# A change to a kernel

A Trainium2 kernel in raw Bass. Each change is traced through the code before it is run; then its result is given, and at the end why.

## The inputs

From the reference program:

~~~python
D_MODEL = 2048
BATCH = 1
SEQ = 256
DEPTH = 1
DEC_BATCH = 8
DEC_SEQ = 1
PAST_LEN = 2048
PAGE_SIZE = 128
N_MEM = 256
CHUNK = 128
GMLP_GROUPS = 6
GMLP_GROUP_DIM = 128
GMLP_WIDTH = GMLP_GROUPS * GMLP_GROUP_DIM
POOL_WINDOWS = (2, 4, 8, 16)
POOL_GROUPS = len(POOL_WINDOWS)
POOL_GROUP_DIM = 192
POOL_WIDTH = POOL_GROUPS * POOL_GROUP_DIM
POOL_STATE = max(POOL_WINDOWS) - 1
XA_HEADS = 4
XA_HEAD_DIM = 128
XA_WIDTH = XA_HEADS * XA_HEAD_DIM
N_BRANCHES = 3
IN_WIDTH = 2 * GMLP_WIDTH + POOL_WIDTH + XA_WIDTH + N_BRANCHES * D_MODEL
SPLITS = (GMLP_WIDTH, 2 * GMLP_WIDTH, 2 * GMLP_WIDTH + POOL_WIDTH,
          2 * GMLP_WIDTH + POOL_WIDTH + XA_WIDTH)
N_EXPERT_GROUPS = 4
EXPERTS_PER_GROUP = 8
N_EXPERTS = N_EXPERT_GROUPS * EXPERTS_PER_GROUP
TOP_K = 2
D_EXPERT = 512
EPS = 1e-6
kernel_name = "hybrid_gmlp_pool_memxattn_hmoe_step"
_drawn_inputs = setup_inputs
def setup_inputs(seed: int = 0) -> dict:
    key = jax.random.key(seed)
    ks = iter(jax.random.split(key, 48))
    f32 = jnp.float32
    def nrm(shape, scale):
        return jax.random.normal(next(ks), shape, f32) * scale
    def gain(shape):
        return 1.0 + 0.05 * jax.random.normal(next(ks), shape, f32)
    G, E = N_EXPERT_GROUPS, EXPERTS_PER_GROUP
    return {
        "x_prompt": nrm((BATCH, SEQ, D_MODEL), 1.0),
        "x_sample": nrm((DEC_BATCH, DEC_SEQ, D_MODEL), 1.0),
        "mem_prompt": nrm((BATCH, N_MEM, D_MODEL), 1.0),
        "cache_mem_k": nrm((DEPTH, DEC_BATCH, N_MEM, XA_HEADS, XA_HEAD_DIM), 1.0),
        "cache_mem_v": nrm((DEPTH, DEC_BATCH, N_MEM, XA_HEADS, XA_HEAD_DIM), 1.0),
        "state_pool": nrm((DEPTH, DEC_BATCH, POOL_STATE, POOL_WIDTH), 1.0),
        "g_mix": gain((DEPTH, D_MODEL)),
        "w_in": nrm((DEPTH, D_MODEL, IN_WIDTH), D_MODEL ** -0.5),
        "ln_v_g": gain((DEPTH, GMLP_WIDTH)),
        "ln_v_b": nrm((DEPTH, GMLP_WIDTH), 0.02),
        "w_s": nrm((DEPTH, GMLP_GROUPS, CHUNK, CHUNK), CHUNK ** -0.5),
        "b_s": gain((DEPTH, GMLP_GROUPS, CHUNK)),
        "w_pool": nrm((DEPTH, POOL_GROUPS, POOL_GROUP_DIM, POOL_GROUP_DIM), POOL_GROUP_DIM ** -0.5),
        "pool_scale": gain((DEPTH, POOL_WIDTH)),
        "g_mem": gain((DEPTH, D_MODEL)),
        "w_mkv": nrm((DEPTH, D_MODEL, 2 * XA_WIDTH), D_MODEL ** -0.5),
        "w_br_a": nrm((DEPTH, GMLP_WIDTH, D_MODEL), GMLP_WIDTH ** -0.5),
        "w_br_b": nrm((DEPTH, POOL_WIDTH, D_MODEL), POOL_WIDTH ** -0.5),
        "w_br_c": nrm((DEPTH, XA_WIDTH, D_MODEL), XA_WIDTH ** -0.5),
        "w_o": nrm((DEPTH, D_MODEL, D_MODEL), D_MODEL ** -0.5),
        "g_ffn": gain((DEPTH, D_MODEL)),
        "w_rg": nrm((DEPTH, D_MODEL, G), D_MODEL ** -0.5),
        "b_rg": nrm((DEPTH, G), 0.01),
        "w_re": nrm((DEPTH, G, D_MODEL, E), D_MODEL ** -0.5),
        "b_re": nrm((DEPTH, G, E), 0.01),
        "w_gate": nrm((DEPTH, G, E, D_MODEL, D_EXPERT), D_MODEL ** -0.5),
        "w_up": nrm((DEPTH, G, E, D_MODEL, D_EXPERT), D_MODEL ** -0.5),
        "w_down": nrm((DEPTH, G, E, D_EXPERT, D_MODEL), D_EXPERT ** -0.5),
        "g_final": gain((D_MODEL,)),
    }
def setup_inputs(seed=0):
    import zlib
    import numpy as np
    out = dict(_drawn_inputs(seed))
    spreads = {}
    factors = {'ln_v_b': 2.935, 'b_re': 8.39}
    for name, (base, spread) in spreads.items():
        noise = np.random.default_rng([zlib.crc32(name.encode()), seed]).standard_normal(out[name].shape)
        drawn = base * np.exp(spread * noise) if base else spread * noise
        out[name] = __import__('jax').numpy.asarray(drawn.astype(out[name].dtype))
    for name, factor in factors.items():
        out[name] = (out[name] * factor).astype(out[name].dtype)
    return out
~~~

## The kernel

This version passes the check below. Parts that the changes do not touch are left out, as marked.

~~~python
import concourse.bass as bass
from concourse import mybir
from contextlib import ExitStack
F32 = mybir.dt.float32
F32R = mybir.dt.float32r
I32 = mybir.dt.int32
ALU = mybir.AluOpType
ACT = mybir.ActivationFunctionType
AX = mybir.AxisListType
P = 128
D = 2048
KT = D // P
TP, TS = 256, 8
T = TP + TS
TILES = ((0, P), (P, P), (TP, TS))
# ... lines 16 to 31 left out
CHUNK = 4096
CC = CHUNK // KT
FAR = 10000.0
N_MKV, N_Z, N_GRP = 8, 22, 8
# ... lines 36 to 40 left out
Z_V, Z_Q, Z_P, Z_U, Z_G = 8, 14, 18, 24, 30
Z_O = Z_G + 6 * N_GRP
Z_END = Z_O + 16
# ... lines 44 to 78 left out
S0 = 32
ACC = ((0, P, 0, P), (0, P, P, P), (S0, S0 + TS, TP - S0, S0 + TS))
# ... lines 81 to 84 left out
def branch_kernel(nc, io, outs):
# ... lines 86 to 89 left out
    with ctx:
# ... lines 91 to 96 left out
        x_all = sb("x_all", 3 * D)
        trunk = sb("trunk", 3 * KT * T)
        side = sb("side", 17424)
        ident = sb("ident", P)
        small = sb("small", 304)
        npass_i = sb("npass_i", 1, I32)
        bank = [ctx.enter_context(nc.psum_tensor(f"bank{i}", [P, 512], F32)) for i in range(8)]
# ... lines 104 to 113 left out
        x = view(x_all, 0, 3, D)
# ... lines 115 to 117 left out
        x_rows = view(trunk, 0, 2, D)
        mem_rows = view(trunk, 2 * KT * T, 2, D)
        mem_squares = view(trunk, KT * T + 2 * BW, D)
# ... lines 121 to 125 left out
        xs_rows, squares = view(side, 0, D), view(side, D, D)
# ... lines 127 to 154 left out
        TW = TS * 33
        ppad = view(side, at, 2 * NH, TW)
        ppad_diag = view(side, at, 2 * NH, TS, 33)[:, :, :, 0]
# ... lines 158 to 162 left out
        qpad_diag = view(side, at, NH, TS, 33)[:, :, :, 0]
        qpad_flat = view(side, at, NH * TW)
        at += NH * TW
        ext = side[:, at:at + 768].rearrange("p (k b t) -> p k b t", k=GG, b=TS)
# ... lines 167 to 176 left out
        TRUNK0 = 4 * CHUNK + P + 3 * D
# ... lines 178 to 251 left out
        acc2 = view(trunk, CHUNK, 2, D)
        gfin = view(trunk, CHUNK + 2 * D, D)
        xgT = view(trunk, CHUNK + 3 * D, KT, P)
        P01 = trunk[:, CHUNK + 3 * D + KT * P:].rearrange("p (t e c) -> p t e c", t=3, e=EPR)
        P01f = view(trunk, CHUNK + 3 * D + KT * P, 3, P)
        hrow = x_all.rearrange("p (t j c) -> p t j c", t=3, j=KT)
        def acc(t, c0, c1):
            return acc2[:, t, c0:c1] if t < 2 else x[S0:S0 + TS, 2, c0:c1]
# ... lines 260 to 268 left out
        rm, rx, rh = view(small, 68, 2), view(small, 70, 3), view(small, 73, 3)
# ... lines 270 to 273 left out
        dg = view(small, 88, GG, TS)
        rc = view(small, 136, 4, 16)
        wsum = view(small, 200, TS)
# ... lines 277 to 287 left out
        z_ready, z_done = sem("z_ready"), sem("z_done")
# ... lines 289 to 299 left out
        sq_blk, h_var, h_sqrt, hsq_ready, rows_last, wr_ok = (
            sem("sq_blk"), sem("h_var"), sem("h_sqrt"), sem("hsq_ready"), sem("rows_last"), sem("wr_ok"))
# ... lines 302 to 313 left out
        half_full, acc2_in = sem("half_full"), sem("acc2_in")
# ... lines 315 to 329 left out
        def _(sp):
# ... lines 331 to 346 left out
            sp.dma_start(xs_rows[0:TS, :], x_sample[:, 0, :]).then_inc(x_in[1], 16)
# ... lines 348 to 418 left out
            sp.dma_start(gfin, g_final.rearrange("(o n) -> o n", o=1).to_broadcast([P, D])).then_inc(gfin_in, 16)
# ... lines 420 to 444 left out
            sp.dma_start(y_sample[:, 0, :], acc(2, 0, D)).then_inc(y_out, 16)
            sp.wait_ge(y_out, 80)
        @block.gpsimd
        def _(pool):
            nc.gpsimd.memset(ident[:, :], 0.0).then_inc(pool_chain, 1)
            pool.wait_ge(pool_chain, 1)
            nc.gpsimd.affine_select(out=ident[:, :], in_=ident[:, :], compare_op=ALU.not_equal, fill=1.0, base=0,
# ... lines 452 to 459 left out
            with nc.allow_non_contiguous_dma(reason="a few hundred words of per-channel constants"):
                pool.dma_start(pscale, pool_scale[0].rearrange("(k p) -> p k", p=P)).then_inc(const_in, 16)
                pool.dma_start(w00[0:TS, :], w_s_cols[0:1, :, 0].to_broadcast([TS, GG])).then_inc(const_in, 16)
# ... lines 463 to 469 left out
            pool.wait_ge(z_done, Z_V)
# ... lines 471 to 477 left out
            pool.wait_ge(z_done, Z_U)
# ... lines 479 to 482 left out
            pool.dma_start(new_gv[0, :, 0, :], vN[0:TS, 2, :]).then_inc(gv_out, 16)
# ... lines 484 to 521 left out
            pool.dma_start(x[S0:S0 + TS, 2, :], x[0:TS, 2, :]).then_inc(acc2_in, 16)
        @block.scalar
        def _(act):
# ... lines 525 to 547 left out
            def take_kv(n):
                next_hi(n)
                dst = kT[:, n, :] if n < NH else vC[:, n - NH, :]
                nc.scalar.activation(dst, take_z(n)[:, 0:NM], ACT.Copy).then_inc(z_done, 1)
# ... lines 552 to 577 left out
            row_sums(xs_rows[0:TS, :], TS, 4)
            nc.scalar.activation(rx, ssx, ACT.Sqrt, scale=1.0 / D, bias=eps_col).then_inc(x_sqrt, 1)
# ... lines 580 to 589 left out
            def row_squares(k):
                act.wait_ge(aux_ready, A_O + k + 1)
                ps = bank[2 + (A_O + k + TURN) % AUX]
                for t, (_, n) in enumerate(TILES):
                    nc.scalar.activation(sq_rows[0:n, t, :], ps[0:n, t * P:(t + 1) * P], ACT.Square, scale=D ** -0.5,
# ... lines 595 to 616 left out
            def take_v(n):
                next_hi(n)
                nc.scalar.activation(vT[:, n - Z_V, :], take_z(n)[:, 0:T], ACT.Gelu).then_inc(z_done, 1)
            def take_q(n):
                next_hi(n)
                nc.scalar.activation(qT[:, n - Z_Q, :], take_z(n)[:, 0:T], ACT.Copy).then_inc(z_done, 1)
            def take_p(n):
                next_hi(n)
                nc.scalar.activation(pT[:, n - Z_P, PAD:PAD + T], take_z(n)[:, 0:T], ACT.Copy).then_inc(z_done, 1)
            def take_u(n):
# ... lines 627 to 630 left out
                nc.scalar.activation(u_tmp[:, k % 3, :], take_z(n)[:, 0:T], ACT.Gelu).then_inc(z_done, 1)
# ... lines 632 to 638 left out
            nc.scalar.activation(rm, ssm, ACT.Sqrt, scale=1.0 / D, bias=eps_col).then_inc(mem_sqrt, 1)
# ... lines 640 to 663 left out
            def gate_unit(g, u):
# ... lines 665 to 668 left out
                if u < 6:
                    nc.scalar.activation(sg[:, u % 2, u // 2, :], bank[u % 2][:, 0:T], ACT.Sigmoid).then_inc(z_done, 1)
# ... lines 671 to 686 left out
            for k in range(KT):
                if k + 2 < KT:
                    split_hi(k % 2, raw_count(N_OUT + k + 2), (z_ready, Z_O + k + 1))
# ... lines 690 to 692 left out
            nc.scalar.activation(rh, ssh, ACT.Sqrt, bias=eps_col).then_inc(h_sqrt, 1)
# ... lines 694 to 696 left out
            nc.scalar.activation(x[0:TS, 2, D - P:D], ps[0:TS, 2 * P:3 * P], ACT.Copy)
            nc.scalar.activation(x[:, 0:2, D - P:D], ps[:, 0:2 * P].rearrange("p (t c) -> p t c", t=2),
# ... lines 699 to 708 left out
            with act.Fori(0, npass) as k:
                with act.Fori(0, ROUNDS) as r:
# ... lines 711 to 713 left out
                    for n in range(4):
# ... lines 715 to 720 left out
                        for t, (p0, p1, _, _) in enumerate(ACC):
# ... lines 722 to 726 left out
                            nc.scalar.activation(y[p0:p1, 3, :], acc(t, n * 512, (n + 1) * 512), ACT.Square,
                                                 scale=D ** -0.5, accum_out=ssh4[p0:p1, t, n:n + 1]).then_inc(sq_done, 1)
            act.wait_ge(f_var, 1)
            for t, (p0, p1, _, _) in enumerate(ACC):
                act.wait_ge(fin_ready, t + 1)
                nc.scalar.activation(y[p0:p1, t, :], bank[2 + t][p0:p1, :], ACT.Square, scale=D ** -0.5,
# ... lines 733 to 739 left out
            nc.scalar.activation(acc(2, 0, 1536), acc(2, 0, 1536), ACT.Copy, scale=rx[S0:S0 + TS, 2:3]).then_inc(ya_final, 1)
        @block.vector
        def _(dve):
# ... lines 743 to 754 left out
            V.memset(one_d, 1.0 / D).then_inc(pad_ok, 1)
# ... lines 756 to 770 left out
            def root_diag(root, i0, i1):
                link(V.reciprocal(r_all[:, i0:i1], r_all[:, i0:i1]))
                dve.wait_ge(id_ok, 1)
                for i in range(i0, i1):
                    V.tensor_scalar(diag[:, i, :], ident[:, :], r_all[:, i:i + 1], None, ALU.mult).then_inc(dg0_ready, 1)
# ... lines 776 to 818 left out
            V.tensor_tensor(dg[0:TS], ident[0:TS, 0:TS].unsqueeze(1).to_broadcast([TS, GG, TS]),
                            w00[0:TS, :].unsqueeze(2).to_broadcast([TS, GG, TS]), ALU.mult).then_inc(dg_ready, 1)
# ... lines 821 to 826 left out
            dve.wait_ge(z_done, NH)
# ... lines 828 to 834 left out
            for t, (_, n) in enumerate(TILES):
# ... lines 836 to 839 left out
            dve.wait_ge(z_done, Z_P)
            V.tensor_copy(qpad_diag, qT[:, :, TP:T]).then_inc(qp_ready, 1)
            link(V.memset(small[:, 82:88], 1.0))
            def ln_stats(t):
                n = TILES[t][1]
# ... lines 845 to 851 left out
            def ln_apply(t):
                n = TILES[t][1]
# ... lines 854 to 881 left out
            def per_token(ps, n):
                return ps[:, 0:n * 32].rearrange("p (h b) -> p h b", h=n)[:, :, 0:TS]
            def u_mult(k):
                dve.wait_ge(z_done, Z_U + k + 1)
# ... lines 886 to 943 left out
            dve.wait_ge(z_done, Z_U)
# ... lines 945 to 959 left out
            V.tensor_tensor(brT[:, 0:GG, TP:T], ps[:, 0:GG * TS].rearrange("p (g t) -> p g t", g=GG),
                            bs[:, :, 0:1].to_broadcast([P, GG, TS]), ALU.add).then_inc(aux_done, 1)
# ... lines 962 to 985 left out
            def merge(g, b):
                split_lo(N_Z + 8 + b, g)
                dve.wait_ge(z_done, g * 6 + (Z_G + 5 + b))
# ... lines 989 to 1012 left out
            def take_rows(k):
                ps = take(A_O + k)
                dve.wait_ge(sq_blk, 3 * (k + 1))
                cols = slice(k * P, (k + 1) * P)
                V.tensor_copy(x[0:TS, 2, cols], ps[0:TS, 2 * P:3 * P])
                V.tensor_copy(x[:, 0:2, cols], ps[:, 0:2 * P].rearrange("p (t c) -> p t c", t=2)).then_inc(aux_done, 1)
            dve.wait_ge(x_zero, 1)
            for k in range(KT):
                dve.wait_ge(xcol_in[k // 2 % 2], 16 * (k // 4 + 1))
                dve.wait_ge(z_ready, Z_O + k + 1)
                V.tensor_tensor(hcol[:, k % HRING, :], hcol[:, k % HRING, :], bank[k % 2][:, 0:T], ALU.add).then_inc(z_done, 1)
                if k == KT - 1:
                    dve.wait_ge(z_done, Z_O + KT)
                    V.tensor_tensor(h_squares, hcol[:, k % HRING, :], hcol[:, k % HRING, :], ALU.mult).then_inc(hsq_ready, 1)
                if k + 2 < KT:
                    split_lo(N_OUT + k + 2)
                if k < KT - 1:
                    take_rows(k)
                if k == KT - 2:
                    link(V.tensor_reduce(ss_part, ssk[:, :, 0:KT - 1], AX.X, ALU.add))
            dve.wait_ge(lg_ready, KT + 1)
            V.tensor_tensor(ssh, bank[7][:, 3 * LG:3 * LG + 3], ss_part, ALU.add).then_inc(h_var, 1)
            dve.wait_ge(router_in, 16 * 7)
            dve.wait_ge(tri_ok, 9)
            dve.wait_ge(h_sqrt, 1)
            link(V.reciprocal(rh, rh))
            for t in range(3):
                ins = V.scalar_tensor_tensor(out=lg[:, t, :], in0=bank[7][:, t * LG:(t + 1) * LG], scalar=rh[:, t:t + 1], in1=lgb,
                                             op0=ALU.mult, op1=ALU.add)
            link(ins)
            def over(a, n):
                return a.unsqueeze(2).to_broadcast([P, 3, n])
            def first_max(vals, n, m, eq, key, km, hot):
                link(V.tensor_reduce(m, vals, AX.X, ALU.max))
                link(V.tensor_tensor(eq, vals, over(m, n), ALU.is_equal))
                link(V.tensor_tensor(key, eq, rev[:, 0:n].unsqueeze(1).to_broadcast([P, 3, n]), ALU.mult))
                link(V.tensor_reduce(km, key, AX.X, ALU.max))
                link(V.tensor_tensor(hot, key, over(km, n), ALU.is_equal))
            gl = lg[:, :, 0:NG]
            gmax, km, gsum, m1, m2, dm, den, w1, w2 = r1[0], r1[1], r1[2], r1[3], r1[4], r1[5], r1[6], r1[7], r1[8]
            ohg = r4[1]
            first_max(gl, NG, gmax, r4[0], r4[2], km, ohg)
            V.tensor_tensor(r4[0], gl, over(gmax, NG), ALU.subtract).then_inc(lg_exp_in, 1)
            link(V.tensor_tensor(t32, lg[:, :, NG:36].rearrange("p t (g e) -> p t g e", g=NG),
                                 ohg.unsqueeze(3).to_broadcast([P, 3, NG, NE]), ALU.mult))
            esel, oh1, oh2, rank, e2, t8 = r8
            link(V.tensor_reduce(esel, t32.rearrange("p t g e -> p t e g"), AX.X, ALU.add))
            link(V.tensor_tensor(beats, esel.unsqueeze(2).to_broadcast([P, 3, NE, NE]),
                                 esel.unsqueeze(3).to_broadcast([P, 3, NE, NE]), ALU.is_ge))
            link(V.tensor_tensor(beats, beats, before_me.unsqueeze(1).to_broadcast([P, 3, NE, NE]), ALU.mult))
            link(V.tensor_tensor(duel, beats, beats.rearrange("p t i j -> p t j i"), ALU.subtract))
            link(V.tensor_reduce(rank, duel, AX.X, ALU.add))
            link(V.tensor_tensor(t8, rank, cut2.unsqueeze(1).to_broadcast([P, 3, NE]), ALU.is_lt))
            for p1, t0, t1 in ((P, 0, 2), (TS, 2, 3)):
                n = t1 - t0
                hot = ohg[0:p1, t0:t1].unsqueeze(3).to_broadcast([p1, n, NG, NE])
                V.tensor_tensor(sel[0:p1, t0:t1], hot, t8[0:p1, t0:t1].unsqueeze(2).to_broadcast([p1, n, NG, NE]),
                                ALU.mult).then_inc(sel_ready, 1)
            dve.wait_ge(sel_ready, 2)
            link(V.tensor_scalar(far, self_, -FAR, FAR, ALU.mult, ALU.add))
            link(V.tensor_tensor(oh1, rank, cut1.unsqueeze(1).to_broadcast([P, 3, NE]), ALU.is_lt))
            link(V.tensor_tensor(oh2, t8, oh1, ALU.subtract))
            link(V.tensor_tensor(e2, oh1, esel, ALU.mult))
            link(V.tensor_reduce(m1, e2, AX.X, ALU.add))
            link(V.tensor_tensor(e2, oh2, esel, ALU.mult))
            dve.wait_ge(rows_last, 1)
            dve.nop().then_inc(aux_done, 1)
            ps = take(A_POS)
            link(V.tensor_tensor(pos[:, :, 0:NX], far, ps[:, 0:96].rearrange("p (t x) -> p t x", t=3), ALU.add))
            def slot_hot(e0, count):
                V.tensor_tensor(P01, pos[:, :, e0].unsqueeze(3).to_broadcast([P, 3, EPR, CAP]),
                                cidx.unsqueeze(1).unsqueeze(1).to_broadcast([P, 3, EPR, CAP]), ALU.is_equal).then_inc(p_step, 1)
                dve.wait_ge(p_step, count)
            def slot_weights(e0):
                V.tensor_tensor(Pw, P01, combx[:, :, e0].unsqueeze(3).to_broadcast([P, 3, EPR, CAP]), ALU.mult).then_inc(p_ready, 1)
            slot_hot(slice(0, EPR), 1)
            link(V.tensor_reduce(m2, e2, AX.X, ALU.add))
            V.tensor_tensor(dm, m2, m1, ALU.subtract).then_inc(lg_exp_in, 1)
            link(V.tensor_reduce(npf[:, 0:1], ps[:, 96:128], AX.X, ALU.max))
            link(V.tensor_scalar(thr2, thr, npf[:, 0:1], None, ALU.is_lt))
            V.tensor_reduce(npf[:, 1:2], thr2, AX.X, ALU.add).then_inc(aux_done, 1)
            dve.wait_ge(aux_done, A_POS + 1)
# ... lines 1095 to 1101 stand in the diff
            take_gather(0, 0, 0)
            dve.wait_ge(lg_exp, 2)
            link(V.tensor_reduce(gsum, r4[0], AX.X, ALU.add))
            link(V.tensor_scalar(den, dm, 1.0, None, ALU.add))
            link(V.tensor_tensor(den, den, gsum, ALU.mult))
            link(V.reciprocal(w1, den))
            link(V.tensor_tensor(w2, w1, dm, ALU.mult))
            link(V.tensor_tensor(e2, oh2, over(w2, NE), ALU.mult))
            link(V.tensor_tensor(esel, oh1, over(w1, NE), ALU.mult))
            link(V.tensor_tensor(esel, esel, e2, ALU.add))
            for p1, t0, t1 in ((P, 0, 2), (TS, 2, 3)):
                n = t1 - t0
                hot = ohg[0:p1, t0:t1].unsqueeze(3).to_broadcast([p1, n, NG, NE])
                V.tensor_tensor(comb[0:p1, t0:t1], hot, esel[0:p1, t0:t1].unsqueeze(2).to_broadcast([p1, n, NG, NE]),
                                ALU.mult).then_inc(sel_ready, 1)
            dve.wait_ge(sel_ready, 4)
            slot_weights(slice(0, EPR))
            V.memset(y[:, 3, :], 0.0).then_inc(y_zero, 1)
            link(V.tensor_scalar(pos[:, :, NX:NX + EPR], pos[:, :, 0:EPR], -float(CAP), None, ALU.add))
            link(V.tensor_copy(combx[:, :, NX:NX + EPR], combx[:, :, 0:EPR]))
            dve.wait_ge(np_ready, 1)
            npass = dve.value_load(npass_i[0:1, 0:1], min_val=1, max_val=9)
            with dve.Fori(0, npass) as k:
                with dve.Fori(0, ROUNDS) as r:
                    it = k * ROUNDS + r
                    def add(n, job):
                        for t, (p0, p1, _, _) in enumerate(ACC):
                            dve.wait_ge(aux_ready, it * JPR + (A_E + job + t + 1))
                            xv = acc(t, n * 512, (n + 1) * 512)
                            V.tensor_tensor(xv, xv, bank[7 - (job + t) % 2][p0:p1, :], ALU.add).then_inc(aux_done, 1)
                    for q in range(1, 8):
                        take_gather(q, it * JPR, q)
                    dve.wait_ge(acc_ready, 2)
                    dve.wait_ge(acc2_in, 16)
                    for t, (p0, p1, _, _) in enumerate(ACC):
                        dve.wait_ge(aux_ready, it * JPR + (A_E + JOB_LATE + t + 1))
                        V.tensor_copy(acc(t, 3 * 512, D), bank[2 + t][p0:p1, :]).then_inc(aux_done, 1)
                    dve.wait_ge(aux_ready, it * JPR + (A_E + JOB_PW + 1))
                    V.tensor_copy(PwT, bank[7 - JOB_PW % 2][:, 0:T]).then_inc(aux_done, 1)
                    slot_hot(bass.ds(r * EPR + EPR, EPR), k * (ROUNDS + 1) + (r + 2))
                    slot_weights(bass.ds(r * EPR + EPR, EPR))
                    dve.wait_ge(silu_done, it + 1)
                    dve.wait_ge(e_used, it * CPR + (CREDIT + 16))
                    V.scalar_tensor_tensor(out=h.rearrange("s j p -> s (j p)"), in0=bank[1][:, :], scalar=slot_rms, in1=hs,
                                           op0=ALU.mult, op1=ALU.mult).then_inc(h_ready, 1)
                    dve.wait_ge(aux_ready, it * JPR + (A_E + JOB_H + 1))
                    V.tensor_copy(hT.rearrange("p j s -> p (j s)"), bank[7 - JOB_H % 2][:, :]).then_inc(aux_done, 1)
                    take_gather(0, it * JPR, JOB_NEXT)
                    dve.wait_ge(sq_done, it * 9 + 1)
                    add(0, JOB_S[0])
                    add(1, JOB_S[1])
                    add(2, JOB_S[2])
                V.tensor_scalar(cidx, cidx, float(CAP), None, ALU.add).then_inc(p_step, 1)
                dve.wait_ge(p_step, k * (ROUNDS + 1) + (ROUNDS + 2))
            dve.wait_ge(sq_done, npass * (9 * ROUNDS) + 1)
            link(V.tensor_reduce(ss_most, ssh4[:, :, 0:3], AX.X, ALU.add))
            V.tensor_scalar(ss_most, ss_most, EPS, None, ALU.add).then_inc(f_var, 1)
            dve.wait_ge(gfin_in, 16)
            for t, (p0, p1, _, _) in enumerate(ACC):
                link(V.tensor_tensor(acc(t, 0, 1536), acc(t, 0, 1536), gfin[p0:p1, 0:1536], ALU.mult))
            def root(t):
                p0, p1, _, _ = ACC[t]
                dve.wait_ge(f_sqrt, t + 1)
                V.reciprocal(rx[p0:p1, t:t + 1], rx[p0:p1, t:t + 1]).then_inc(f_rms, 1)
                dve.wait_ge(f_rms, t + 1)
            def scale(t, c0, c1):
                return V.tensor_scalar(acc(t, c0, c1), acc(t, c0, c1), rx[:, t:t + 1], None, ALU.mult)
            def scale_last(t):
                p0, p1, _, _ = ACC[t]
                return V.scalar_tensor_tensor(out=acc(t, 1536, D), in0=bank[2 + t][p0:p1, :], scalar=rx[p0:p1, t:t + 1],
                                              in1=gfin[p0:p1, 1536:D], op0=ALU.mult, op1=ALU.mult)
            root(0)
            scale(0, 0, 1024).then_inc(y_final, 1)
            scale(0, 1024, 1536)
            scale_last(0).then_inc(y_final, 1)
            root(1)
            scale(1, 0, 1024).then_inc(y_final, 1)
            scale_last(1).then_inc(y_final, 1)
            root(2)
            scale_last(2).then_inc(y_final, 1)
        @block.tensor
        def _(pe):
            mm, tr = nc.tensor.matmul, nc.tensor.transpose
# ... lines 1185 to 1188 left out
            def z(n):
                if n >= 2:
                    pe.wait_ge(z_done, n - 1)
                return bank[n % 2]
            pe.wait_ge(id_ok, 1)
            def three_products(ps, b, x_hi, x_lo, k0, k1, lo, rows=None):
                for j in range(k0, k1):
# ... lines 1196 to 1200 left out
                    mm(ps[:, 0:n], w_hi[b][:, j, :], x_hi[:, j, :], start=j == k0, stop=False)
                    mm(ps[:, 0:n], w_hi[b][:, j, :], x_lo[:, j, :], start=False, stop=False)
                    ins = mm(ps[:, 0:n], w_lo[b][:, j, :], x_hi[:, j, :], start=False, stop=j == k1 - 1)
# ... lines 1204 to 1215 left out
            def spread(base, parts):
                ps = aux(base)
                for i, c0, n in parts:
                    ins = mm(ps[:, c0:c0 + n], ones_0[0:n, :], diag[0:n, i, 0:n], start=True, stop=True)
                ins.then_inc(aux_ready, 1)
            def scores(hd):
                ps = aux(A_SC[hd])
                for t in range(2):
                    ins = mm(ps[:, t * NM:(t + 1) * NM], qT[:, hd, t * P:(t + 1) * P], kT[:, hd, :], start=True, stop=True)
                ins.then_inc(aux_ready, 1)
            def probs_turn(hd):
# ... lines 1227 to 1229 left out
                for m in range(2):
                    for t in range(2):
                        ins = tr(bank[7][:, m * NM + t * P:m * NM + (t + 1) * P], Pp[hd % 2][t][:, m * P:(m + 1) * P],
                                 ident[:, :])
                ins.then_inc(ht_ready, 1)
            def head(hd):
                ps = aux(A_HO[hd])
                pe.wait_ge(ht_done, hd + 1)
                for m in range(2):
                    ins = mm(ps[:, 0:TP], kvV[:, m, hd * P:(hd + 1) * P], PpT[hd % 2][m], start=m == 0, stop=m == 1)
                ins.then_inc(aux_ready, 1)
            def sample_scores(ps, b0, b1):
                for b in range(b0, b1):
                    pe.wait_ge(cache_in[b % 6], 16 * (b // 6 + 1))
                    for hd in range(NH):
                        ins = mm(ps[32 * hd:32 * hd + 32, 0:NM], qpad[:, hd, 32 * b:32 * b + 32], kbuf[b % 6][:, hd, :],
                                 start=b == 0, stop=b == TS - 1)
                return ins
            VALUE_COUNT = (32, 32, 32, 32, 48, 48, 48, 48)
            def sample_values(ps, b0, b1):
                for b in range(b0, b1):
                    pe.wait_ge(cache_in[(b + 2) % 6], VALUE_COUNT[b])
                    for m in range(2):
                        for hd in range(NH):
                            ins = mm(ps[32 * hd:32 * hd + 32, 0:P], ppad[:, m * NH + hd, 32 * b:32 * b + 32],
                                     vbuf[(b + 2) % 6][:, m, hd * P:(hd + 1) * P], start=b + m == 0, stop=b + m == TS)
# ... lines 1256 to 1260 left out
            spread(A_R, ((2, 0, P), (3, P, P), (4, TP, TS)))
# ... lines 1262 to 1268 left out
            for t in range(2):
                ps = aux(A_VR + t)
                for hd in range(NH):
                    ins = tr(ps[:, hd * P:(hd + 1) * P], vC[:, hd, t * P:(t + 1) * P], ident[:, :])
                ins.then_inc(aux_ready, 1)
            for t, (t0, cnt) in enumerate(TILES):
                for i in range(2):
                    ps, n = aux(A_VN + 2 * t + i), 4 - 2 * i
                    for g in range(n):
                        ins = tr(ps[0:cnt, g * P:(g + 1) * P], vT[:, 4 * i + g, t0:t0 + cnt], ident[:, :])
                    ins.then_inc(aux_ready, 1)
            blk(10)
            pe.wait_ge(z_done, Z_P)
# ... lines 1282 to 1288 left out
            sample_scores(ss, 6, TS).then_inc(aux_ready, 1)
# ... lines 1290 to 1296 left out
            for m in range(2):
                ins = tr(ps[:, m * P:(m + 1) * P], Ps[:, m * P:(m + 1) * P], ident[:, :])
# ... lines 1299 to 1308 left out
            sample_values(so, 6, TS).then_inc(aux_ready, 1)
# ... lines 1310 to 1312 left out
            probs_turn(3)
            ps = aux(A_OT)
            pe.wait_ge(aux_done, A_SO + 1)
            tr(ps[:, 0:P], so_sb, ident[:, :]).then_inc(aux_ready, 1)
            blk(17)
            head(3)
            pe.wait_ge(ln_done, 1)
            pe.wait_ge(wsT_ok, 1)
            for t in range(2):
                for i in range(2):
                    ps, n = aux(A_MX + 2 * t + i), 4 - 2 * i
                    for g in range(n):
                        ins = mm(ps[:, g * P:(g + 1) * P], vN[:, t, (4 * i + g) * P:(4 * i + g + 1) * P], wsT[:, 4 * i + g, :],
                                 start=True, stop=True)
                    ins.then_inc(aux_ready, 1)
            ps = aux(A_MX + 4)
            pe.wait_ge(dg_ready, 1)
            for g in range(GG):
                ins = mm(ps[:, g * TS:(g + 1) * TS], vN[0:TS, 2, g * P:(g + 1) * P], dg[0:TS, g, :], start=True, stop=True)
            ins.then_inc(aux_ready, 1)
            for n in range(18, N_Z):
                blk(n)
            def pooled():
                pe.wait_ge(diff_ready, 1)
                pe.wait_ge(pool_in, 16)
                i = 0
                for k, ks in enumerate(POOL_IN):
                    ps = aux(A_PL + k)
                    for kb in ks:
                        ins = mm(ps[:, 0:T], wp[:, i, :], diff[:, kb, :], start=kb == ks[0], stop=kb == ks[-1])
                        i += 1
                    ins.then_inc(aux_ready, 1)
            def gates(g, u):
                pe.wait_ge(z_done, g * 6 + (Z_G + u - 1))
                three_products(bank[u % 2], u % 2, xn_hi, xn_lo, 0, KT, lo_after(N_Z + u, g)).then_inc(z_ready, 1)
            def branches(g):
                pe.wait_ge(br_split, 3)
                for b in range(2):
                    pe.wait_ge(merged, g * 2 + (b + 1))
                    for i, (k0, k1) in enumerate(((0, 6), (6, 12), (12, 16))):
                        ins = three_products(bank[2 + 3 * b + i], b, br_hi, br_lo, k0, k1,
                                             lo_after(N_Z + 6 + b, g))
                    ins.then_inc(br_ready, 1)
            gates(0, 0)
            pooled()
            for u in range(1, 6):
                gates(0, u)
            branches(0)
            with pe.Fori(1, N_GRP) as g:
                for u in range(6):
                    gates(g, u)
                branches(g)
            pe.wait_ge(merged, 2 * N_GRP)
            def out_rows(k):
                ps = aux(A_O + k)
                pe.wait_ge(z_done, Z_O + k + 1)
                for t, (t0, cnt) in enumerate(TILES):
                    ins = tr(ps[0:cnt, t * P:(t + 1) * P], hcol[:, k % HRING, t0:t0 + cnt], ident[:, :])
                ins.then_inc(aux_ready, 1)
            def logits(k):
                pe.wait_ge(z_done, Z_O + k + 1)
                for t, (t0, cnt) in enumerate(TILES):
                    ins = mm(bank[7][0:cnt, t * LG:(t + 1) * LG], hcol[:, k % HRING, t0:t0 + cnt], wr[:, k, :], start=False,
                             stop=False)
                ins.then_inc(lg_ready, 1)
            def beside(k):
                def rows(j):
                    if k == 0 and j >= KT - 2:
                        pe.wait_ge(merged, 2 * N_GRP + j + 3 - KT)
                    if k == 1 and j == 4:
                        pe.wait_ge(tri_ok, 2)
                        mm(bank[7][:, 0:4 * NX], ident[:, :], sel4, start=True, stop=False)
                    if k and j == 8:
                        out_rows(k - 1)
                    if k and j == 12:
                        logits(k - 1)
                return rows
            pe.wait_ge(wr_ok, 1)
            for c in range(8):
                for b in range(2):
# ... lines 1393 to 1398 stand in the diff
                t0, cnt = TILES[t]
# ... lines 1400 to 1410 stand in the diff
            mm(ps[:, 0:4 * NX], tri, sel4, start=True, stop=False)
            for u in range(3):
# ... lines 1413 to 1420 stand in the diff
                for jj in range(2):
# ... lines 1422 to 1433 stand in the diff
            with pe.Fori(0, npass) as k:
                with pe.Fori(0, ROUNDS) as r:
                    it = k * ROUNDS + r
                    def eaux(q):
                        pe.wait_ge(aux_done, it * JPR + (A_E + q - 1))
                        return bank[7 - q % 2]
                    def scatter_late():
                        pe.wait_ge(y_ready, it * 4 + 1)
                        pe.wait_ge(y_zero, 1)
                        for t, (_, _, t0, cnt) in enumerate(ACC):
                            mm(bank[2 + t][0:cnt, :], PwT[:, t0:t0 + cnt], y[:, 3, :], start=False,
                               stop=True).then_inc(aux_ready, 1)
                    def last_columns(t):
                        cnt = ACC[t][3]
                        rows = acc2[:, t, 3 * 512:D] if t < 2 else x[:, 2, 3 * 512:D]
                        mm(bank[2 + t][0:cnt, :], ident[:, 0:cnt], rows, start=True, stop=False)
                    def scatter(n):
                        for t, (_, _, t0, cnt) in enumerate(ACC):
                            ps = eaux(JOB_S[n] + t)
                            if t == 0:
                                pe.wait_ge(y_ready, it * 4 + (n + 2))
                            mm(ps[0:cnt, :], PwT[:, t0:t0 + cnt], y[:, n, :], start=True, stop=True).then_inc(aux_ready, 1)
                    for c in range(CPR):
                        s = EORDER[c % ESLOTS]
                        if c == 1:
                            pe.wait_ge(aux_done, it * JPR + (A_E + 1))
                            gather(1, it * JPR, 1)
                        if 1 <= c < 7:
                            gather(c + 1, it * JPR, c + 1)
                        if c == 7:
                            scatter_late()
                        if c == 8:
                            ps = eaux(JOB_PW)
                            pe.wait_ge(p_ready, it + 1)
                            for t, (t0, cnt) in enumerate(TILES):
                                ins = tr(ps[:, t0:t0 + cnt], Pwf[0:cnt, t, :], ident[0:cnt, 0:cnt])
                            ins.then_inc(aux_ready, 1)
                        if c == 0:
                            pe.wait_ge(aux_done, it * JPR + (A_E + JOB_NEXT + 1 - JPR))
                        elif c < 8:
                            pe.wait_ge(aux_done, it * JPR + (A_E + c + 1))
                        if c == 17:
                            pe.wait_ge(p_step, k * (ROUNDS + 1) + (r + 2))
                            gather(0, it * JPR, JOB_NEXT)
                        if c in (18, 20, 22):
                            scatter((c - 18) // 2)
                        if c == 19:
                            pe.wait_ge(aux_done, it * JPR + (A_E + JOB_LATE + 3))
                            last_columns(0)
                        if c == 21:
                            last_columns(1)
                        if c == 16:
                            ps = eaux(JOB_H)
                            pe.wait_ge(h_ready, it + 1)
                            for j in range(4):
                                ins = tr(ps[:, j * P:(j + 1) * P], h[:, j, :], ident[:, :])
                            ins.then_inc(aux_ready, 1)
                            pe.wait_ge(aux_done, it * JPR + (A_E + JOB_H + 1))
                        pe.wait_ge(full[s], it * expert_full(CPR - ESLOTS + c % ESLOTS) + expert_full(c))
                        w = e_slot[s].rearrange("p (j e n) -> p j e n", e=EPR, j=2)
                        for jj in range(2):
                            if jj and c == CPR - 1:
                                last_columns(2)
                                pe.wait_ge(half_full, it * 16 + 16)
                            for e in range(EPR):
                                sl = slice(e * CAP, (e + 1) * CAP)
                                if c < 16:
                                    j = 2 * (c % 8) + jj
                                    ins = mm(bank[c // 8][sl, :], xgT[:, j, sl], w[:, jj, e, :], start=j == 0, stop=j == KT - 1)
                                else:
                                    n, j = (c - 16) // 2, 2 * (c % 2) + jj
                                    ins = mm(bank[2 + n][sl, :], hT[:, j, sl], w[:, jj, e, :],
                                             start=j == 0, stop=j == 3)
                        ins.then_inc(e_used, 1)
            pe.wait_ge(y_ready, npass * (4 * ROUNDS) + 1)
            for t, (_, _, t0, cnt) in enumerate(ACC):
                mm(bank[2 + t][0:cnt, :], PwT[:, t0:t0 + cnt], y[:, 3, :], start=False, stop=True).then_inc(fin_ready, 1)
_INS = ["x_prompt", "x_sample", "x_cols", "mem_prompt", "mem_cols", "k_cols", "cache_mem_v", "state_cols", "gain_cols",
        "dense_units", "ln_v_g", "ln_v_b", "w_s_cols", "b_s", "pool_blocks", "pool_scale", "w_rg", "b_rg", "w_re", "b_re",
        "expert_chunks", "g_final"]
# ... lines 1514 to 1525 left out
def columns(*rows):
    import numpy as np
    x = np.concatenate([np.asarray(r).reshape(-1, D) for r in rows])
    return np.ascontiguousarray(x.reshape(-1, KT, P).transpose(2, 1, 0))
def pack_units(w_mkv, w_in, w_br_a, w_br_b, w_br_c, w_o):
# ... lines 1531 to 1541 left out
    for g in range(N_GRP):
        for u in range(8):
            c0 = g * CC + u % 2 * P
            put(N_MKV + N_Z + 8 * g + u, branches[:, c0:c0 + P] if u >= 6 else
                win[:, GATE_COL + u // 2 * D + c0:GATE_COL + u // 2 * D + c0 + P])
# ... lines 1547 to 1549 left out
def key_columns(cache_k):
    import numpy as np
    k = np.asarray(cache_k)[0].reshape(TS, P, 2, NH, DH)
    return np.ascontiguousarray(k.transpose(0, 4, 3, 2, 1).reshape(TS, DH, NH, NM))
def state_columns(state):
    import numpy as np
    out = np.zeros((P, GG, TS, PAD), np.float32)
    out[..., :NST] = np.asarray(state)[0].reshape(TS, NST, GG, P).transpose(3, 2, 0, 1)
    return out.reshape(P, GG * TS * PAD)
# ... lines 1559 to 1565 left out
def kernel(**inputs):
# ... lines 1567 to 1570 left out
    arrays, ins, outs = {}, [], []
# ... lines 1572 to 1591 left out
    res[5] = res[5].reshape(P, GG, TS, PAD)[..., 1:].transpose(2, 3, 1, 0).reshape(1, TS, NST, BW)
    return tuple(res)
~~~

## The check

Each version is built for the chip and then run in the instruction-level simulator with its race detector on. The run must end, and the outputs must be finite and agree with the reference within bounds. A version can fail by a data race, a semaphore race, a deadlock, NaN or inf, wrong values, a read of memory that it has not written, or a refusal by the build. The simulator fills memory that was never written with NaN and refuses most reads of bytes that still belong to an earlier tile.

## Change 1, to the kernel above

~~~diff
--- before.py
+++ after.py
@@ -1095,7 +1095,7 @@
             V.tensor_copy(npass_i[:, :], npf[:, 1:2]).then_inc(np_ready, 1)
             def take_gather(q, base, job):
                 dve.wait_ge(aux_ready, base + (A_E + job + 1))
-                if q == 0:
+                if q == 1:
                     V.tensor_copy(slot_rms, bank[7 - job % 2][:, 2 * P:2 * P + 1])
                 V.tensor_tensor(xgT[:, 2 * q:2 * q + 2, :], bank[7 - job % 2][:, 0:2 * P].rearrange("p (j t) -> p j t", j=2),
                                 gffnr[:, 2 * q:2 * q + 2].unsqueeze(2).to_broadcast([P, 2, P]), ALU.mult).then_inc(aux_done, 1)
@@ -1393,6 +1393,11 @@
                     k = 2 * c + b
                     three_products(z(Z_O + k), b, mg_hi, mg_lo, 0, KT, lo_after(N_OUT + k),
                                    beside(k)).then_inc(z_ready, 1)
+            def stay_busy(n):
+                for _ in range(n):
+                    mm(bank[0][:, 0:P], ident[:, :], ident[:, :], start=True, stop=True)
+            pe.wait_ge(z_done, Z_O + KT - 1)
+            stay_busy(2)
             logits(KT - 1)
             pe.wait_ge(hsq_ready, 1)
             for t in (2, 0, 1):
@@ -1400,11 +1405,13 @@
                 ins = mm(bank[7][0:cnt, 3 * LG + t:3 * LG + t + 1], h_squares[:, t0:t0 + cnt], one_d, start=False, stop=t == 1)
             ins.then_inc(lg_ready, 1)
             out_rows(KT - 1)
+            stay_busy(3)
             pe.wait_ge(rows_last, 1)
             for t in range(2):
                 if t == 0:
                     pe.wait_ge(aux_done, A_O + KT - 1)
                 mm(bank[2 + t][:, :], ident[:, :], x[:, t, 3 * 512:D], start=True, stop=False)
+            stay_busy(5)
             pe.wait_ge(sel_ready, 2)
             pe.wait_ge(tri_ok, 9)
             ps = aux(A_POS)
@@ -1413,8 +1420,7 @@
                 ins = mm(ps[:, (u + 1) * NX:4 * NX].rearrange("p (t x) -> p t x", x=NX), ones,
                          self_[:, u, :].unsqueeze(1).to_broadcast([P, 3 - u, NX]), start=False, stop=u == 2)
             ins.then_inc(aux_ready, 1)
-            pe.wait_ge(acc2_in, 16)
-            mm(bank[4][0:S0 + TS, :], ident[:, 0:S0 + TS], x[:, 2, 3 * 512:D], start=True, stop=False)
+            stay_busy(4)
             def gather(q, base, job):
                 pe.wait_ge(aux_done, base + (A_E + job - 1))
                 ps = bank[7 - job % 2]
@@ -1422,12 +1428,14 @@
                     for t in range(3):
                         ins = mm(ps[:, jj * P:(jj + 1) * P], hrow[:, t, 2 * q + jj, :], P01f[:, t, :],
                                  start=t == 0, stop=t == 2)
-                if q == 0:
+                if q == 1:
                     for t in range(3):
                         ins = mm(ps[:, 2 * P:2 * P + 1], P01f[:, t, :], rh[:, t:t + 1], start=t == 0, stop=t == 2)
                 ins.then_inc(aux_ready, 1)
             pe.wait_ge(p_step, 1)
             gather(0, 0, 0)
+            pe.wait_ge(acc2_in, 16)
+            mm(bank[4][0:S0 + TS, :], ident[:, 0:S0 + TS], x[:, 2, 3 * 512:D], start=True, stop=False)
             pe.wait_ge(np_ready, 1)
             npass = pe.value_load(npass_i[0:1, 0:1], min_val=1, max_val=9)
             pe.wait_ge(aux_done, A_E + 1)
~~~

### Trace

1. Hunks in order.
 - `take_gather`: the `slot_rms` copy moves from q 0 to q 1.
 - After the out loop: `stay_busy(n)`, n matmuls of `ident` by `ident` into `bank[0][:, 0:P]`, with a new wait `z_done >= Z_O + KT - 1` and n = 2.
 - `stay_busy(3)` after `out_rows(KT - 1)`; `stay_busy(5)` after the bank 2 and 3 seeds.
 - `stay_busy(4)` takes the place of `wait_ge(acc2_in, 16)` and the bank 4 seed.
 - `gather`: the `rh` column moves from q 0 to q 1.
 - The `acc2_in` wait and the bank 4 seed come back after `gather(0, 0, 0)`.

2. Does `slot_rms` still exist before its readers? In round it, PE at c = 1 runs `gather(1, it * JPR, 1)`, job 1, bank 6, and writes column 256 there. DVE's `take_gather(1, ...)` waits for aux_ready base + A_E + 2 and reads `bank[7 - 1]`, the same bank. The printed reader is the `h` instruction, behind `e_used` 16 of the round. PE's c = 7 waits for `aux_done` A_E + 8, which follows q 7's evacuation, so e_used 16 implies that q 1's copy is done.

3. Is `P01` still the right round's at q 1? It is rewritten by `slot_hot(bass.ds(r * EPR + EPR, EPR), ...)`, which DVE reaches after `take_gather` 1 to 7 and `JOB_PW`. In round 0, a middle round and the last, gather 1 therefore sees the same `P01` as gather 0 of that round. The next write of `slot_rms` comes a round later, after DVE's `wait_ge(silu_done, it + 1)`. Both halves moved together.

4. Does `stay_busy` hit a live bank 0? Z_G = 30, Z_O = 30 + 48 = 78, so k = 14 is unit 92 in bank 0 and k = 15 is unit 93 in bank 1. DVE's read of bank 0 for k = 14 raises z_done to 93 = Z_O + KT - 1, which is the value waited for. The next bank 0 writers are PE's c = 0 matmuls with `start=j == 0`, later in the same queue; the Trainium skill's TensorE page says matmuls start and complete in program order. `first_mm` clears only bank 0's bits, so the open groups in banks 7, 2 and 3 keep theirs. Operands are fp32 `ident`, already used as both stationary and moving operand.

5. Bank 4's seed is now later. Its consumer `scatter_late` at c = 7 is later still on PE, and `gather(0, 0, 0)` uses bank 7, so bank 4 itself is unaffected.

6. What else did the early `acc2_in` wait order? The semaphore belongs to `pool.dma_start(x[S0:S0 + TS, 2, :], x[0:TS, 2, :])`, which writes partitions 32 to 39 of x tile 2, all 2048 columns. The gather's stationary operand is `hrow[:, t, 2 * q + jj, :]` with t up to 2, and `hrow = x_all.rearrange("p (t j c) -> p t j c", t=3, j=KT)`. So `gather(0, 0, 0)` at t = 2 reads all 128 partitions of x tile 2, columns 0 to 255, partitions 32 to 39 included: bytes that the DMA writes.

7. Does another wait put the DMA's completion before that read? Gather 0 waits for `p_step` 1 and `aux_done` A_E - 1. p_step 1 comes from DVE's first `slot_hot`; before it DVE waits for lg_ready, router_in, tri_ok, h_sqrt, sel_ready, rows_last and the A_POS matmuls. None is an increment of this DMA. DVE's own `wait_ge(acc2_in, 16)` stands inside the round loop. The DMA is the last instruction of the pool block, so no later pool increment can carry its completion. Its source includes the last 128 columns, which ACT copies as the sample rows of k = 15. The pool waits ahead of it are left out, but no wait there could order its completion before the gather. On the gather side, no PE wait ahead of it names acc2_in.

8. Would the values differ? Rows 32 to 39 are meant to have zero selection in `P01` for t = 2, so the products should be zero either way. The overlap remains a read beside a DMA write. Gathers 1 to 7 follow the moved wait and are ordered.

9. Weighing: the `slot_rms` move, the dummy matmuls and the bank 4 seed hold. The moved `acc2_in` wait leaves the first gather's read of x tile 2, partitions 32 to 39, unordered with the pool DMA into them. The forecast is a data race reported at that gather.

Verdict before the run: it fails with a data race (chance of passing: 8 in 100).

### Result

The version failed with a data race.

~~~text
RaceCondition: Single-core race (core 0)
READ(x_all) without proper synchronization with prior op WRITE(x_all) that updates acc2_in to 16, but this READ only waited on acc2_in >= 0. The prior op is SDMA packets on SWDGE queue 0 (qPoolDynamic) engines 0,1,2,3,4,5,6,7 (#21 on engine 0).
Prior Instruction I-745 :  PL DMACopy wait:S[rows_last]>=1 out=[dt.float32@x_all_set+200704:[[6144, 8], [1, 2048]]] in=[dt.float32@x_all_set+4096:[[6144, 8], [1, 2048]]] queue=qPoolDynamic mode=Copy oob_is_err=True cce_op=AluOpType.bypass single_packet=False ant_dge_precooked=False  update:S[acc2_in]+=16
Current Instruction I-6258 :  PE Matmult out=[dt.float32@bank7_set:[[512, 128], [1, 128]]] in=[dt.float32@trunk_set+12544:[[12672, 128], [1, 128]], dt.float32@x_all_set+4096:[[6144, 128], [1, 128]]] start_tensor_calc=False stop_tensor_calc=True tile_size=(128, 128) tile_position=(0, 0) 
~~~

## Trying a fix

Steps 6 and 7 found it: I-745 is the pool DMA, its output offset 200704 = 32 * 6144 + 4096, updating acc2_in to 16; I-6258 is gather 0's t = 2 read of 128 partitions from offset 4096, with acc2_in >= 0.

~~~diff
--- before.py
+++ after.py
@@ -1434,6 +1434,6 @@
                 ins.then_inc(aux_ready, 1)
             pe.wait_ge(p_step, 1)
+            pe.wait_ge(acc2_in, 16)
             gather(0, 0, 0)
-            pe.wait_ge(acc2_in, 16)
             mm(bank[4][0:S0 + TS, :], ident[:, 0:S0 + TS], x[:, 2, 3 * 512:D], start=True, stop=False)
             pe.wait_ge(np_ready, 1)
~~~

The full count of 16 now precedes gather 0, so the DMA has landed before any gather reads x tile 2. The bank 4 seed stays after the gather and is covered too. The kernel before the change already waited for acc2_in ahead of this gather, so no new wait cycle arises. What remains is a hidden fault in the dummy matmuls on bank 0 or the moved slot_rms column; both hold in the trace, so the risk is small. Chance of passing: 94 in 100.

The patched version passed the check.

The run confirms that ordering the first gather behind the DMA removes the race; the patched version was not run on a chip. The patch cures the fault: PE now waits for the write before the read. It gives up the overlap of the DMA with that gather, while the seed of bank 4 stays late. A wait inside `gather` ahead of the t = 2 product would also order the read (not run). The `slot_rms` move and the dummy matmuls passed together, none tested alone.

## Why change 1 failed

The rule, from the message and the Trainium skill's DMA page, is that only the full completion count proves that a DMA's data has landed. The DMA's own wait for `rows_last` lets it start; PE passing `rows_last` and `p_step` shows nothing of its end. In the first kernel `pe.wait_ge(acc2_in, 16)` stood ahead of this gather, and PE order covered it.

On a chip the sums would likely survive (not run): zero times old or new finite bytes stays zero. The initialisation that would make the selection zero and the old bytes finite is left out.

The trace in hindsight. The forecast was right. Step 6 decided it, by setting the DMA's partitions against the gather's 128 rows at t = 2; step 7 then showed that no printed wait joins them.

Step 7 left the pool waits ahead of the DMA open; the message prints `rows_last` >= 1. Step 8's "meant to have zero selection" rests on left-out lines, and no run tested it. The patched version keeps the `slot_rms` move, the dummy matmuls and the late bank 4 seed, so the check accepts them together, as steps 2 to 5 argued.

To carry over. When a semaphore wait moves later in an engine's queue, check every instruction it passes for reads or writes of the bytes it guarded (for a DMA, also writes of its source) that no other wait orders, full-partition slices included, even where a zero weight makes those rows count for nothing.
